# A change to a kernel

A Trainium2 kernel in raw Bass. Each change is traced through the code before it is run; then its result is given, and at the end why.

## The inputs

From the reference program:

~~~python
D_MODEL = 1024
BATCH = 1
SEQ = 256
DEPTH = 2
GRID_W = 64
CTX_LEN = 256
ROPE_BASE = 10000.0
EPS = 1e-6
N_MOD = 6
N_EVEN = (DEPTH + 1) // 2
N_ODD = DEPTH // 2
ATTN_BLK = 128
CONV_W = 4
CONV_PAD = (2, 1)
MLA_HEADS = 8
MLA_NOPE = 64
MLA_ROPE = 32
MLA_QK = MLA_NOPE + MLA_ROPE
MLA_V = 64
MLA_Q_RANK = 384
MLA_KV_RANK = 256
LRU_WIDTH = 512
LRU_BLOCKS = 8
LRU_BLOCK_DIM = LRU_WIDTH // LRU_BLOCKS
LRU_C = 8.0
AB_IN = MLA_Q_RANK + MLA_KV_RANK + MLA_ROPE + 2 * LRU_WIDTH
AB_OUT = MLA_HEADS * MLA_V + LRU_WIDTH
SWA_HEADS = 8
SWA_KV_HEADS = 2
SWA_HD = 64
WINDOW = 128
SSD_HEADS = 8
SSD_HD = 64
SSD_INNER = SSD_HEADS * SSD_HD
SSD_STATE = 128
SSD_GROUPS = 2
SSD_CHUNK = 128
SSD_CONV_DIM = SSD_INNER + 2 * SSD_GROUPS * SSD_STATE
CD_IN = SWA_HEADS * SWA_HD + 2 * SWA_KV_HEADS * SWA_HD + SSD_INNER + SSD_CONV_DIM + 2 * SSD_HEADS
CD_OUT = SWA_HEADS * SWA_HD + SSD_INNER
N_EXPERTS = 32
N_GROUPS = 4
EXPERTS_PER_GROUP = N_EXPERTS // N_GROUPS
TOP_K = 2
~~~

The reference program's inputs, by name, type and shape:

~~~text
x: float32 [1, 256, 1024]
c: float32 [1, 1024]
ctx: float32 [1, 256, 1024]
c_ctx: float32 [1024]
ada_w: float32 [2, 1024, 6144]
ada_b: float32 [2, 6144]
norm1_g: float32 [2, 1024]
norm2_g: float32 [2, 1024]
ab_w_in: float32 [1, 1024, 1696]
ab_w_out: float32 [1, 1024, 1024]
mla_q_norm_g: float32 [1, 384]
mla_w_q_up: float32 [1, 384, 768]
mla_kv_norm_g: float32 [1, 256]
mla_w_kv_up: float32 [1, 256, 1024]
mla_q_head_g: float32 [1, 96]
mla_k_head_g: float32 [1, 96]
lru_conv_w: float32 [1, 4, 512]
lru_conv_b: float32 [1, 512]
lru_w_a: float32 [1, 2, 8, 64, 64]
lru_b_a: float32 [1, 2, 512]
lru_w_x: float32 [1, 2, 8, 64, 64]
lru_b_x: float32 [1, 2, 512]
lru_lambda: float32 [1, 2, 512]
cd_w_in: float32 [1, 1024, 2320]
cd_w_out: float32 [1, 1024, 1024]
swa_q_head_g: float32 [1, 64]
swa_k_head_g: float32 [1, 64]
swa_sink: float32 [1, 8]
ssd_conv_w: float32 [1, 4, 1024]
ssd_conv_b: float32 [1, 1024]
ssd_a_log: float32 [1, 2, 8]
ssd_dt_bias: float32 [1, 2, 8]
ssd_d: float32 [1, 2, 8]
ssd_norm_g: float32 [1, 512]
router_w: float32 [1024, 32]
router_b: float32 [32]
moe_w_gate: float32 [2, 32, 1024, 512]
moe_w_up: float32 [2, 32, 1024, 512]
moe_w_down: float32 [2, 32, 512, 1024]
~~~

## The kernel

This version passes the check below. Parts that the changes do not touch are left out, as marked.

~~~python
import numpy as np
from contextlib import ExitStack
import concourse.bass as bass
from concourse import mybir
F32 = mybir.dt.float32
I32 = mybir.dt.int32
U32 = mybir.dt.uint32
ALU = mybir.AluOpType
ACT = mybir.ActivationFunctionType
AX = mybir.AxisListType
P = 128
D = 1024
KC = D // P
SEQ = 256
NT = 4
LT = SEQ // P
# ... lines 17 to 19 left out
BANK = 512
QR, KVR, RP = 384, 256, 32
NH, NOPE, QK, VD = 8, 64, 96, 64
# ... lines 23 to 27 left out
NE, NG, EPG, TOPK, DE = 32, 4, 8, 2, 512
MB = 32
MAXB = [(n * TOPK) // MB + NE for n in (2 * SEQ, SEQ)]
CB = P // MB
# ... lines 32 to 36 left out
        self.engine, self.sem, self.n = engine, sem, 0
    def step(self, ins):
        self.n += 1
        ins.then_inc(self.sem, 1)
        self.engine.wait_ge(self.sem, self.n)
# ... lines 42 to 46 left out
def cut(region, offset, *dims):
    n = int(np.prod(dims))
    flat = region[:, offset:offset + n]
    if len(dims) == 1:
        return flat
    names = "abcd"[:len(dims)]
    spec = f"p ({' '.join(names)}) -> p {' '.join(names)}"
    return flat.rearrange(spec, **{k: v for k, v in zip(names[1:], dims[1:])})
class Core:
    def __init__(self, nc, ctx, ins, outs):
# ... lines 57 to 63 left out
        self.ht_flat = sb("ht", NT * D)
        self.scr = sb("scratch", 15360)
        self.x = cut(self.x_flat, 0, NT, D)
        self.h = cut(self.h_flat, 0, NT, D)
        self.ht = cut(self.ht_flat, 0, KC, T)
        self.ident = sb("ident", P)
# ... lines 70 to 75 left out
        self.ps = [ctx.enter_context(nc.psum_tensor(f"bank{b}", [P, BANK], F32)) for b in range(8)]
        self.mod = nc.dram_tensor("mod", [2, 2 * NMOD * D], F32).ap()
        self.sorted_out = nc.dram_tensor("sorted_out", [(MAXB[0] + 1) * MB, D], F32).ap()
        self.act_chain = Chain(nc.scalar, self.sem("act_chain"))
        self.dve_chain = Chain(nc.vector, self.sem("dve_chain"))
        self.pool_chain = Chain(nc.gpsimd, self.sem("pool_chain"))
        self.stage_sems = []
    def sem(self, name):
        self.n_sem += 1
        handle = self.nc.alloc_semaphore(name=f"{name}_{self.n_sem}")
        self.stage_sems.append(handle)
        return handle
# ... lines 88 to 91 left out
    def bank(self, b, *dims):
        return cut(self.ps[b], 0, *dims)
    def hold_clock(self, out, n):
        width = out.shape[1] // P
        for _ in range(n):
            self.nc.tensor.matmul(out.rearrange("p (a f) -> p a f", f=P), self.ident[:],
                                  self.ident[:].unsqueeze(1).to_broadcast([P, width, P]), start=True, stop=True, skip_group_check=True)
class Modulation:
# ... lines 100 to 116 left out
        step, v = self.c.dve_chain.step, self.c.nc.vector
# ... lines 118 to 121 left out
    def load_weights(self, engine, a, done):
        layer, ch = self.chunks[a]
        w = self.c.i["ada_w"].rearrange("l (p k) m -> p l k m", k=KC)[:, layer]
        engine.dma_start(self.ring[a % len(self.ring)], w[:, :, ch * BANK:(ch + 1) * BANK]).then_inc(done, 16)
    def load_half_slot(self, engine, a, done):
        layer, ch = self.chunks[a]
        slot, half = ch // 2, a % 2
# ... lines 129 to 133 left out
        w, half = self.half_slot(a), a % 2
# ... lines 135 to 144 left out
    def load_tables(self, engine, done):
        i, Q = self.c.i, self.Q
        for q in range(Q):
# ... lines 148 to 152 left out
            for pair in range(len(self.scales) // 2):
                layer, ch = self.chunks[self.scales[2 * pair]]
                src = i[f"norm{ch // 6 + 1}_g"][layer].rearrange("(ch q n) -> q ch n", q=Q, n=P)[q]
                engine.dma_start(self.rows_of(self.gain, q, 2 * pair, 2 * pair + 2), src.partition_broadcast(2)).then_inc(done, 16)
    def product(self, a, bank, part=0):
# ... lines 158 to 163 left out
    def finish(self, a, bank, done, part=0):
        v = self.c.nc.vector
        row = self.bias[:, a * P:(a + 1) * P]
        last = v.tensor_tensor(row, self.c.ps[bank][:, part * P:part * P + P], row, ALU.add)
# ... lines 168 to 179 left out
def first_stage(c, md, first_chunk, other_chunks):
# ... lines 181 to 198 left out
    streams = [(c.ident[:], i["ident"]), (c.x[:, 0:LT, :], i["x"].rearrange("b (t p) d -> p (b t) d", p=P)),
# ... lines 200 to 204 left out
        c.sem(x) for x in ("ada_product", "ada_rows_copied", "ada_rows_turned", "shift_columns", "scale_columns"))
# ... lines 206 to 208 left out
    rows = cut(c.ring[0], 0, md.n, P)
    eps_set, means, roots, scaled, turned = (c.sem(x) for x in ("eps_set", "square_means", "roots_ready", "rows_scaled", "x_turned"))
# ... lines 211 to 221 left out
    with nc.Block() as block:
        @block.sync
        def _(sp):
            sp.dma_start(cond[:, 0, :], i["c"].rearrange("b (p k) -> p (b k)", k=KC)).then_inc(cond_in, 16)
            sp.dma_start(cond[:, 1, :], i["c_ctx"].rearrange("(p k) -> p k", k=KC)).then_inc(cond_in, 16)
            for a in range(md.n):
                md.load_half_slot(sp, a, w_in[a])
            sp.wait_ge(rows_t, 1)
            first_chunk(sp)
            other_chunks(sp)
        @block.scalar
        def _(act):
            for dst, src in streams + vectors:
                act.dma_start(dst, src).then_inc(loaded, 16)
            act.wait_ge(cond_in, 32)
            nc.scalar.activation(md.silu[:, :, :], cond[:, :, :], ACT.Silu).then_inc(cond_ready, 1)
            act.wait_ge(eps_set, 1)
            nc.scalar.activation(c.stat[:, NT + 1:NT + 2], eps, ACT.Sqrt)
            act.wait_ge(loaded, n_setup)
            for s in range(2):
                for t in range(s * LT, (s + 1) * LT):
                    nc.scalar.activation(c.h[:, t, :], c.x[:, t, :], ACT.Square, scale=D ** -0.5, accum_out=ss[:, t:t + 1]).then_inc(means, 1)
                act.wait_ge(means, (s + 1) * LT)
                of_stream = ss[:, s * LT:(s + 1) * LT]
                nc.scalar.activation(of_stream, of_stream, ACT.Sqrt, bias=eps).then_inc(roots, 1)
            act.wait_ge(shift_ready, 1)
            act.wait_ge(scale_ready, 2)
            for s in range(2):
                for b in (0, 2):
                    act.wait_ge(turned, turned_count(s, b))
                    for k in (2 * b, 2 * b + 1):
                        nc.scalar.activation(c.ht[:, k, s * W:(s + 1) * W], c.bank(4 * (1 - s) + b, 2, W)[:, k % 2, :], ACT.Identity,
                                             bias=modcol[:, s, 0, k:k + 1], scale=modcol[:, s, 1, k:k + 1])
        @block.tensor
        def _(pe):
# ... lines 257 to 260 left out
            def turn_rows(a):
                pe.wait_ge(rows_out, a + 1)
                nc.tensor.matmul(c.ps[2][:, a * P:(a + 1) * P], rows[:, a, :], c.ident[:], start=True, stop=True,
                                 skip_group_check=True).then_inc(rows_turned, 1)
# ... lines 265 to 330 left out
def mod_row(c, stream, layer, slot, n=1):
    at = (layer * NMOD + slot) * D
    return c.mod[stream, at:at + n * D].partition_broadcast(P)
# ... lines 334 to 338 left out
    nc, step = c.nc, c.dve_chain.step
# ... lines 340 to 342 left out
    nc, step = c.nc, c.dve_chain.step
# ... lines 344 to 356 left out
def conv_channels(c, dst, src, m, w_cols, b_col, width, streams=2):
    nc, step = c.nc, c.dve_chain.step
# ... lines 359 to 367 left out
    nc, step = c.nc, c.dve_chain.step
# ... lines 369 to 378 left out
    nc, step = c.nc, c.dve_chain.step
# ... lines 380 to 407 left out
        self.sp = [c.scr[:, 15272 + 8 * j:15280 + 8 * j] for j in range(3)]
# ... lines 409 to 422 left out
def project_lru_stage(c, m, w_in, md, ada_in):
    nc, i = c.nc, c.i
    S = c.sem
    cb = c.cols_ab
    NB = 4
# ... lines 428 to 441 left out
        S(x) for x in ("log_a_ready", "tanh_ready", "a_ready", "root_in_ready", "root_ready", "lru_gate_gelu"))
# ... lines 443 to 451 left out
    with nc.Block() as block:
        @block.sync
        def _(sp):
            for d in range(2):
                for g, name in enumerate(("lru_w_a", "lru_w_x")):
                    for half in range(2):
                        src = i[name][0, d].rearrange("(j two) r q -> two r j q", two=2)[half]
                        at = 64 * (half ^ g)
                        sp.dma_start(m.wg[64 * half:64 * half + 64, d, :, at:at + 64], src).then_inc(gates_in, 16)
            sp.wait_ge(product, 4)
            load_chunk(c, sp, i["ab_w_in"], w_in, CHUNKS_AB, 3)
            sp.wait_ge(cleared, 16 * len(parts))
            sp.dma_start(m.wq, i["mla_w_q_up"].rearrange("o (k p) n -> p (o k) n", p=P)).then_inc(up_in, 16)
            sp.dma_start(m.wkv, i["mla_w_kv_up"].rearrange("o (k p) n -> p (o k) n", p=P)).then_inc(up_in, 16)
            sp.wait_ge(product, 8)
            md.load_weights(sp, 0, ada_in[0])
            sp.wait_ge(scaled_in, 1)
            md.load_weights(sp, 1, ada_in[1])
        @block.gpsimd
        def _(pool):
            zero_pads(c, m.xrp, 4)
            pool.sem_inc(pads, 1)
            none, rows = c.scr[:, 10144:10144 + D], c.sorted_out.shape[0]
            nc.gpsimd.memset(none, 0.0).then_inc(zeros, 1)
            pool.wait_ge(zeros, 1)
            for r in parts:
                n = min(P, rows - r)
                pool.dma_start(c.sorted_out[r:r + n, :], none[0:n, :]).then_inc(cleared, 16)
            pool.wait_ge(cleared, 16 * len(parts))
        @block.tensor
        def _(pe):
# ... lines 483 to 498 left out
            def gates(n):
# ... lines 500 to 502 left out
                for g in range(2):
                    for half in range(2):
                        rows, to = slice(64 * half, 64 * half + 64), slice(64 * (half ^ g), 64 * (half ^ g) + 64)
# ... lines 506 to 520 left out
        def _(act):
# ... lines 522 to 528 left out
            for n in range(8):
# ... lines 530 to 537 left out
                if n % 2:
                    t = n // 2
                    act.wait_ge(out_v, t + 1)
                    rows = c.ps[(4 + t) % NB][:, 0:QR]
# ... lines 542 to 561 left out
            for t in range(NT):
                u = by_vector[-1] + 1 + t
                copy_out(u)
                latent, turned = (c.ps[u % NB][:, 0:KVR], c.ps[u % NB][:, KVR:KVR + RP])
# ... lines 566 to 635 left out
def mla_stage(c, m, md, ada_in, used, next_chunks):
    nc, i = c.nc, c.i
    S = c.sem
    lat_mean, lat_root, lat_norm, lat_turned, cq_t, ckv_t = (
        S(x) for x in ("latent_mean", "latent_root", "latent_normed", "latent_turned", "cq_turned_copied", "ckv_turned_copied"))
    up_squared, gains_set = S("up_squared"), S("gain_columns_set")
    up, up_out, mean_r, root_r, head_ready, head_turned, head_copied = (
        S(x) for x in ("up_product", "up_copied", "head_mean", "head_root", "head_ready", "head_turned", "head_t_copied"))
    query_turned = S("query_latent_turned")
    small_in, preset, tables_in, columns = S("mla_small_in"), S("mod_tables_preset"), S("mod_tables_in"), S("cond_columns")
# ... lines 646 to 649 left out
    rows = [w.rearrange("p (h f) -> p h f", h=NH) for w in m.work]
# ... lines 651 to 663 left out
        def _(sp):
            sp.dma_start(m.qg, row_bcast(i["mla_q_head_g"])).then_inc(small_in, 16)
            sp.dma_start(m.kg, row_bcast(i["mla_k_head_g"])).then_inc(small_in, 16)
            sp.dma_start(m.rope_flat, i["rope_ab"]).then_inc(small_in, 16)
            for j, name in enumerate(("mla_q_head_g", "mla_k_head_g")):
                col = i[name].rearrange("o (f one) -> (o f) one", one=1)
                sp.dma_start(m.gain_cols[0:NOPE, 2 * j:2 * j + 1], col[0:NOPE]).then_inc(small_in, 16)
                sp.dma_start(m.gain_cols[0:QK, 2 * j + 1:2 * j + 2], col).then_inc(small_in, 16)
            for a in range(2, md.n):
                if a >= R:
                    sp.wait_ge(ada_product, a - R + 1)
                md.load_weights(sp, a, ada_in[a % R])
            for load, freed in zip(next_chunks, (md.n - 3, md.n - 2, md.n)):
                sp.wait_ge(ada_product, freed)
                load(sp)
        @block.gpsimd
        def _(pool):
            for j in range(2):
                nc.gpsimd.memset(m.gain_cols[NOPE:QK, 2 * j:2 * j + 1], 1.0).then_inc(gains_set, 1)
                pool.wait_ge(gains_set, j + 1)
            md.preset_tables(preset)
            pool.wait_ge(preset, 2)
            md.load_tables(pool, tables_in)
            nc.clear_and_free_semaphores(used)
# ... lines 688 to 845 left out
def attention_stage(c, units, q_of, k_of, v_of, scale, dst_t, p, pt, sink=None, mask=None, sp_work=None, sp_end=None, md=None, out=None, store_rows=None, ada_in=None, freed=None, norm=None):
# ... lines 847 to 849 left out
    scored, masked, nmax_r, exp_r, p_ready, turned, pt_ready, product, out_r = (
        c.sem(x) for x in ("scored", "masked", "negative_max", "exp_done", "probs_ready", "probs_turned", "probs_t_copied", "pv_product", "attn_copied"))
# ... lines 852 to 868 left out
    with nc.Block() as block:
        @block.sync
        def _(sp):
            if store_rows:
                store_rows(sp)
            if out:
                out.load_gates(sp)
            load_tables(c, moe, sp)
            if md:
                R = len(md.ring)
                sp.wait_ge(ada_product, 1)
                md.load_weights(sp, R, ada_in[0])
            if sp_work:
                sp_work(sp)
            if freed:
                products, load = freed
                sp.wait_ge(out_product, products)
                load(sp)
            if md:
                for a in range(R + 1, md.n):
                    sp.wait_ge(ada_product, a - R + 1)
                    md.load_weights(sp, a, ada_in[a % R])
                sp.wait_ge(ada_done, md.n)
                md.store(sp, stored)
                if sp_end:
                    sp_end(sp)
                sp.wait_ge(stored, 16 * md.Q * len(md.segments))
        @block.gpsimd
        def _(pool):
            if md:
                md.preset_tables(preset)
                pool.wait_ge(preset, 2)
                md.load_tables(pool, tables_in)
# ... lines 902 to 989 left out
        def _(dve):
            step = c.dve_chain.step
            def maximum(u):
                h, t, k0 = units[u]
                dve.wait_ge(scored, u + 1)
# ... lines 995 to 1020 left out
            for u in range(n):
# ... lines 1022 to 1034 left out
                if u % 2:
# ... lines 1036 to 1040 left out
                    if j in out_after:
                        if out_before(j) == 0:
                            dve.wait_ge(out.gate_in, 16 * len(out.streams))
# ... lines 1044 to 1048 left out
RING = 3
YB = 4
class Output:
    def __init__(self, c, layer, tiles, after, left, wo, halves, gates_at, tmps_at, wo_in):
        self.c, self.layer, self.wo, self.halves, self.wo_in = c, layer, wo, halves, wo_in
        self.units = [(t, q) for t in tiles for q in range(2)]
        self.after, self.left = after, left
        self.gate_in = c.sem("out_gate_in")
        self.streams = sorted({t // LT for t in tiles})
        self.gates = [c.scr[:, gates_at + s * D:gates_at + (s + 1) * D] for s in self.streams]
        self.tmps = [c.scr[:, at:at + BANK] for at in tmps_at]
    def load_gates(self, engine):
        for s in self.streams:
            engine.dma_start(self.gates[s], mod_row(self.c, s, self.layer, 2)).then_inc(self.gate_in, 16)
# ... lines 1063 to 1068 left out
    def add(self, u, bank, tmp):
        (t, q), c, v = self.units[u], self.c, self.c.nc.vector
        cols = slice(q * BANK, (q + 1) * BANK)
        c.dve_chain.step(v.tensor_tensor(tmp, c.ps[bank][:], self.gates[t // LT][:, cols], ALU.mult))
        return v.tensor_tensor(c.x[:, t, cols], c.x[:, t, cols], tmp, ALU.add)
class MoE:
    def __init__(self, c, layer):
# ... lines 1076 to 1089 stand in the diff
        self.rw = cut(c.scr, 0, KC, NE)
        self.rb = c.scr[:, 256:288]
        self.count = c.scr[:, 288:320]
        self.before = cut(c.scr, 320, 2, P)
# ... lines 1094 to 1110 left out
        self.prior, self.spare = c.scr[:, 1960:1992], c.scr[:, 1992:2024]
        self.nb_col, self.key_col, self.prior_col, self.e_col, self.place_col, self.back_col = (c.scr[:, j:j + 1] for j in range(1950, 1956))
        self.modcol = cut(c.scr, 3024 if layer else 1868, 2, 2, KC)
        self.stack = c.scr[:, 1900:1932]
        self.steps = c.scr[:, 1932:1932 + nt * P // MB]
# ... lines 1116 to 1122 stand in the diff
            self.pick = cut(c.scr, 128, nt, MB)
            self.w_wide, self.match = (c.scr[:, at:at + TOPK * nt * P] for at in (1216, 1728))
            self.spread, self.gated, self.gate_rows = (c.scr[:, at:at + D // CB] for at in (2240, 2496, 2752))
            self.slot_col = c.scr[:, 3008:3009]
            self.cur, self.cur_first = (cut(c.scr, at, 2, nt) for at in (3012, 3016))
            self.sum_banks = [[c.ps[4 + 2 * t + half] for half in range(2)] for t in range(nt)]
# ... lines 1129 to 1133 left out
        self.xt = cut(c.scr, 576, KC, MB)
# ... lines 1135 to 1140 left out
        self.spare_down = {RING + a: (place, c.sem(f"spare_down_in{a}")) for a, place in enumerate(places[:1 + layer])}
        self.semaphores += [done for _, done in self.spare_down.values()]
        self.pair = cut(c.scr, 4096, NT, 2, D)
        self.gate = [c.ht[:, 0:4, s * LT * P:(s + 1) * LT * P] for s in range(2)]
def output_front_stage(c, m, tiles, ahead, out, sp_work):
    nc, nt = c.nc, m.nt
    S = c.sem
    product, taken = S("out_product"), S("out_added")
    means, roots, scaled, turned, ht_ready, ht_odd, h_ready = (
        S(x) for x in ("square_means", "roots_ready", "rows_scaled", "x_turned", "ht_ready", "ht_odd", "h_ready"))
    part_logits, part_copied, logits, scored, chosen, ranked, stacked = (
# ... lines 1152 to 1158 stand in the diff
        ahead_rows, ahead_col, places = c.ps[4][:, 0:NE], c.ps[5][0:NE, 0:1], c.bank(6, 3, NE)
    streams = range(nt // LT)
    last_stream = nt // LT - 1
    ss, rest = m.sum_sq, [t for t in tiles if t >= ahead]
    W = LT * P
    left_units = [out.units[u] for u, _ in out.left]
# ... lines 1165 to 1170 stand in the diff
            sp_work(sp)
            sp.wait_ge(product, left)
            load_matrix(c, m, sp, 1, 1, "moe_w_gate")
            if m.layer == 0:
# ... lines 1175 to 1198 stand in the diff
                if t >= first_tile:
                    act.wait_ge(taken, 2 * (t - first_tile) + 2)
# ... lines 1201 to 1203 left out
            def evict(s, banks):
                for b in banks:
                    act.wait_ge(turned, 4 * s + b + 1)
# ... lines 1207 to 1210 left out
            act.wait_ge(m.cols_in, 16 * len(streams))
# ... lines 1212 to 1217 left out
            for s in streams:
                act.wait_ge(part_logits, s + 1)
# ... lines 1220 to 1225 stand in the diff
                s = t // LT
                pe.wait_ge(scaled, t + 1)
                for b in range(4):
                    if s > 0 and t % LT == 0:
                        pe.wait_ge(ht_ready, 4 * (s - 1) + b + 1)
                    for k in (2 * b, 2 * b + 1):
                        last = nc.tensor.transpose(c.bank(4 + b, 2, LT, P)[:, k % 2, t % LT, :], c.h[:, t, k::KC], c.ident[:])
                    if t % LT == LT - 1:
                        last.then_inc(turned, 1)
            def part_product(s):
# ... lines 1236 to 1240 left out
                for i in range(KC // CB):
                    for q in range(CB):
                        k = q * (KC // CB) + i
                        last = nc.tensor.matmul(c.ps[3 * s][MB * q:MB * q + MB, 0:W], m.rw[:, k, :], c.ht[:, k, s * W:(s + 1) * W],
                                                start=i == 0, stop=i == KC // CB - 1)
                last.then_inc(part_logits, 1)
            for n, (t, q) in enumerate(left_units):
                out.product(out.left[n][0], (n + 1) % 4, out.left[n][1]).then_inc(product, 1)
                if n == (0 if last_stream else left - 1):
                    for ready in range(min(LT, first_tile)):
# ... lines 1251 to 1255 left out
            pe.wait_ge(m.small_in, 64)
# ... lines 1257 to 1261 left out
            c.hold_clock(c.ps[3][:], 1)
            part_product(last_stream)
            pe.wait_ge(stacked, 1)
            for s in streams:
                pe.wait_ge(part_copied, s + 1)
# ... lines 1267 to 1274 stand in the diff
            else:
                pe.wait_ge(scored, 1)
                c.hold_clock(c.ps[7][:], 6)
            rank, prior, every = c.bank(2, 16, NE), m.before[:, 0, :], m.before[:, 1, :]
            c.hold_clock(c.ps[0][:] if m.summed else c.ps[7][:], 4)
            if m.summed:
                c.hold_clock(c.ps[0][:, 0:2 * P], 1)
            pe.wait_ge(chosen, 1)
            nc.tensor.matmul(rank[:, 0:nt + 1, :], prior, m.oh_and_none, start=True, stop=False)
            for t in range(nt):
                last = nc.tensor.matmul(rank[:, t + 1:nt + 1, :], every, m.oh[:, t:t + 1, :].to_broadcast([P, nt - t, NE]),
                                        start=False, stop=t == nt - 1)
            last.then_inc(ranked, 1)
            if m.summed:
                pe.wait_ge(weights_ready, 1)
                for k in range(TOPK):
                    for t in tiles:
                        nc.tensor.matmul(c.bank(3, TOPK, nt, P)[:, k, t, :], c.wsel[:, k * NT + t:k * NT + t + 1].to_broadcast([P, P]), c.ident[:],
                                         start=True, stop=True)
            spare = c.ps[1][:, 2 * P:4 * P] if m.summed else c.ps[7][:]
            c.hold_clock(spare, 1 if m.summed else 2)
            pe.wait_ge(compared, 1)
            nc.tensor.matmul(ahead_rows, m.before[0:NE, 1, :], m.ahead[0:NE, :], start=True, stop=True)
            nc.tensor.matmul(ahead_col, m.ahead[0:NE, :], m.before[0:NE, 1, 0:1], start=True, stop=True).then_inc(load_ranks, 1)
            pe.wait_ge(h_ready, nt)
            pe.wait_ge(picked, 1)
            last = gather_rows(c, m, m.pick_0, range(early))
            if early == nt:
                last.then_inc(gathered, 1)
            pe.wait_ge(placed, 1)
            nc.tensor.matmul(places, m.before[0:NE, 1, :], m.sums[0:NE, :, :], start=True, stop=True).then_inc(sums_ready, 1)
            if early < nt:
                gather_rows(c, m, m.pick_0, range(early, nt)).then_inc(gathered, 1)
            if early < nt:
                c.hold_clock(spare[:, 0:2 * P], 1)
            else:
                pe.wait_ge(first_turned, 1)
                c.hold_clock(c.ps[0][:], 1)
            pe.wait_ge(bounds_out, 1)
            m.first_end = pe.value_load(c.bound[0:1, 1:2], min_val=1, max_val=MAXB[m.layer])
        @block.vector
        def _(dve):
# ... lines 1317 to 1324 left out
            v.tensor_reduce(m.stack, c.ident[:].rearrange("p (q e) -> p e q", e=MB), AX.X, ALU.add).then_inc(stacked, 1)
            dve.wait_ge(m.small_in, 64)
# ... lines 1327 to 1348 left out
            dve.wait_ge(out.gate_in, 16 * len(streams))
# ... lines 1350 to 1356 left out
            dve.wait_ge(m.cols_in, 16 * len(streams))
            for b in (1, 3):
                dve.wait_ge(turned, 4 * last_stream + b + 1)
# ... lines 1360 to 1363 left out
            dve.wait_ge(scored, 1)
# ... lines 1365 to 1420 left out
            if early == nt:
                dve.wait_ge(gathered, 1)
                turn_gathered(c, m).then_inc(first_turned, 1)
# ... lines 1424 to 1434 left out
def load_matrix(c, m, sp, e, j, name):
    at = slice(e, e + 1) if isinstance(e, int) else bass.ds(e, 1)
    if name == "moe_w_down":
        dst, src, done = m.down[j], c.i[name].rearrange("l e (p k) n -> l p e (k n)", k=DE // P), m.down_in[j]
    else:
        dst, src, done = m.gu[j][:, int(name == "moe_w_up")], c.i[name].rearrange("l e (p k) n -> l p e (k n)", k=KC), m.gu_in[j]
    sp.dma_start(dst.rearrange("p k n -> p (k n)"), src[m.layer][:, at, :].rearrange("p e n -> p (e n)")).then_inc(done, 16)
def load_half(c, m, sp, e, j, name, half, done):
    at = slice(e, e + 1) if isinstance(e, int) else bass.ds(e, 1)
    dst, k = (m.down[j], DE // P) if name == "moe_w_down" else (m.gu[j][:, int(name == "moe_w_up")], KC)
    n = dst.shape[2]
    src = c.i[name].rearrange("l e (p k) n -> l p e (k n)", k=k)[m.layer][:, at, half * k // 2 * n:(half + 1) * k // 2 * n]
    sp.dma_start(dst[:, half * k // 2:(half + 1) * k // 2, :].rearrange("p k n -> p (k n)"), src.rearrange("p e n -> p (e n)")).then_inc(done, 16)
# ... lines 1448 to 1453 left out
    for half in range(2):
# ... lines 1455 to 1460 left out
def load_gate_up(c, m, sp, e, j):
    load_matrix(c, m, sp, e, j, "moe_w_gate")
    load_matrix(c, m, sp, e, j, "moe_w_up")
# ... lines 1464 to 1472 stand in the diff
        sp.dma_start(m.modcol[:, s], c.mod[s, at:at + 2 * D].rearrange("(a p k) -> p a k", a=2, k=KC)).then_inc(m.cols_in, 16)
    load_router(c, m, sp)
    if m.summed:
        for q in range(CB):
            at = (m.layer * NMOD + 5) * D + q * (D // CB)
            sp.dma_start(m.gate_rows[MB * q:MB * q + MB, :], c.mod[0, at:at + D // CB].partition_broadcast(MB)).then_inc(m.gate_in, 16)
def load_router(c, m, sp):
    sp.dma_start(m.rw, c.i["router_w"].rearrange("(p k) e -> p k e", k=KC)).then_inc(m.small_in, 16)
    sp.dma_start(m.rb, c.i["router_b"].partition_broadcast(P)).then_inc(m.small_in, 16)
# ... lines 1482 to 1495 stand in the diff
                                c.bank(2, 16, NE)[:, 0:nt, :], ALU.mult, ALU.add))
    step(v.tensor_tensor(m.pairs, m.chosen, m.rank[:, 0:nt, :].unsqueeze(1).to_broadcast([P, TOPK, nt, NE]), ALU.mult))
    step(v.tensor_reduce(m.cur, m.pairs, AX.X, ALU.add))
    if m.summed:
# ... lines 1500 to 1502 left out
def experts_stage(c, m, used=()):
    nc, nt = c.nc, m.nt
    S = c.sem
    gathered, xt_ready, gu_first, gu_product, silu_r, hm_ready, hmt_ready, y_product, y_copied = (
        S(x) for x in ("rows_gathered", "rows_turned", "gate_up_first_half", "gate_up_product", "silu_ready", "hidden_ready", "hidden_turned",
                       "down_product", "block_out_copied"))
# ... lines 1509 to 1513 left out
    FQ, DQ = DE // CB, D // CB
# ... lines 1515 to 1520 left out
    with nc.Block() as block:
        @block.sync
        def _(sp):
            spare = range(RING, RING + len(m.spare_down))
# ... lines 1525 to 1561 left out
            for s in range(nt // LT):
                sp.dma_start(m.gate[s], mod_row(c, s, m.layer, 5).rearrange("p (k n) -> p k n", n=LT * P)).then_inc(m.gate_in, 16)
        if used:
            @block.gpsimd
            def _(pool):
                nc.clear_and_free_semaphores(list(used))
        @block.tensor
        def _(pe):
            def gather():
                gather_rows(c, m, m.pick, range(nt)).then_inc(gathered, 1)
# ... lines 1572 to 1578 stand in the diff
                    down_loads = rounds * 16
                place_0, place_last = (isinstance(e, int) and e == at for at in (0, NE - 1))
                first = 0 if place_0 else bound(pe, e, 0, last_block - 1)
                end = m.first_end if place_0 else bound(pe, e + 1, 1, last_block)
                gu_loads = rounds * 32 + 32 if j or isinstance(rounds, int) and rounds == 0 else rounds * 32 + 64
                gu_waits = [(w, 32) for w in m.last_gu_in] if place_last else [(m.gu_in[j], gu_loads), None]
                down_waits = [(w, 16) for w in m.last_down_in] if place_last else [(down_in, down_loads), None]
# ... lines 1586 to 1653 left out
        def _(dve):
# ... lines 1655 to 1661 left out
            def pick(n):
# ... lines 1663 to 1683 left out
def experts_sum_stage(c, m, out):
    nc, nt = c.nc, m.nt
    S = c.sem
    gathered, xt_ready, gu_first, gu_product, silu_r, hm_ready, hmt_ready, y_product = (
        S(x) for x in ("rows_gathered", "rows_turned", "gate_up_first_half", "gate_up_product", "silu_ready", "hidden_ready", "hidden_turned", "down_product"))
# ... lines 1689 to 1694 left out
    FQ, DQ = DE // CB, D // CB
# ... lines 1696 to 1701 left out
    with nc.Block() as block:
        @block.sync
        def _(sp):
            spare = range(RING, RING + len(m.spare_down))
# ... lines 1706 to 1750 left out
        def _(pe):
            def gather():
                gather_rows(c, m, m.pick, range(nt)).then_inc(gathered, 1)
# ... lines 1754 to 1759 left out
            def add_block(n, stop, slots=False):
# ... lines 1761 to 1764 left out
                for turn in range(2):
                    if turn:
                        pe.wait_ge(half_added, n)
                    for q in range(CB):
                        t = (q + turn) % 2
                        last = nc.tensor.matmul(m.sum_banks[t][q // 2][:, q % 2 * DQ:(q % 2 + 1) * DQ], m.spread[MB * q:MB * q + MB, t * P:(t + 1) * P],
                                                m.gated[MB * q:MB * q + MB, :], start=False, stop=stop and turn == 1, skip_group_check=True)
                    last.then_inc(added if turn else half_added, 1)
# ... lines 1773 to 1779 stand in the diff
                    down_loads = rounds * 16
# ... lines 1781 to 1783 left out
                gu_loads = rounds * 32 + 32 if j or isinstance(rounds, int) and rounds == 0 else rounds * 32 + 64
                gu_waits = [(w, 32) for w in m.last_gu_in] if place_last else [(m.gu_in[j], gu_loads), None]
                down_waits = [(w, 16) for w in m.last_down_in] if place_last else [(down_in, down_loads), None]
# ... lines 1787 to 1825 left out
        def _(act):
            act.wait_ge(slots_known, 1)
            nc.scalar.activation(m.w_wide, c.ps[3][:], ACT.Copy).then_inc(weights_wide, 1)
            n = total(act)
            with act.Fori(0, n) as b:
                act.wait_ge(gu_product, b + 1)
                nc.scalar.activation(m.sg, c.ps[1][:, 0:FQ], ACT.Silu).then_inc(silu_r, 1)
            act.wait_ge(added, n + 1)
            for t in range(nt):
                nc.scalar.activation(c.x[:, t, BANK:D], m.sum_banks[t][1][:], ACT.Copy).then_inc(copied[t], 1)
        @block.vector
        def _(dve):
# ... lines 1838 to 1845 left out
            def pick(n):
# ... lines 1847 to 1849 left out
                v.tensor_tensor(m.pick, m.hit[:, 0], m.hit[:, 1], ALU.add).then_inc(picked, 1)
# ... lines 1851 to 1916 left out
        self.sp = [cut(c.scr, o + 128 + 64 * j, NT, 2 * SH) for j in range(3)]
# ... lines 1918 to 1940 left out
def combine_project_ssd_stage(c, mo, m, prefetch, w_in, load_wo, used):
    nc, i = c.nc, c.i
    S = c.sem
    QUERY, XBC, GATE = 4, 6, 14
    TILE_ORDER = (0, 1, QUERY, 2, 3, QUERY + 1)
    tiles, streams = range(NT), range(NT // LT)
# ... lines 1947 to 1950 left out
    cols_in, eps_set, means, roots, scaled, turned, act_evicted, dve_evicted = (
        S(x) for x in ("mod_columns_in", "eps_set", "square_means", "roots_ready", "rows_scaled", "x_turned", "ht_even", "ht_odd"))
# ... lines 1953 to 1958 left out
        S(x) for x in ("xs_turned", "xs_copied", "cumulated", "cb_product", "cb_masked", "row_broadcast", "exponent_ready", "decay_ready",
                       "mixer_ready", "pair_done", "y_done"))
    y_mean, y_root, y_sq, consts = S("y_mean"), S("y_root"), S("y_squares"), S("ones_set")
    kb_ready, to_end_ready, xdt_end, b_turned, b_copied, state_product, state_out, c_ready = (
        S(x) for x in ("kb_ready", "decay_to_end", "inputs_to_end", "b_turned", "b_copied", "state_product", "state_copied", "c_scaled"))
# ... lines 1964 to 1966 left out
        S(x) for x in ("head_mean", "head_root", "head_ready", "head_turned", "head_t_copied", "queries_copied"))
# ... lines 1968 to 2000 left out
        def _(sp):
            row = (mo.layer + 1) * NMOD * D
            for s in streams:
                sp.dma_start(modcol[:, s], c.mod[s, row:row + 2 * D].rearrange("(a p k) -> p a k", a=2, k=KC)).then_inc(cols_in, 16)
            for t in tiles:
                sp.wait_ge(gathered[t], 32)
            prefetch(sp)
            sp.dma_start(m.bias, i["ssd_dt_bias"].rearrange("o d h -> o (d h)")[0].partition_broadcast(P)).then_inc(steps_in, 16)
            sp.dma_start(m.alog, i["ssd_a_log"].rearrange("o d h -> o (d h)")[0].partition_broadcast(P)).then_inc(steps_in, 16)
            loads = [(m.tri, i["tri"].rearrange("p (a b) -> p a b", a=4)), (m.far, i["far"].rearrange("p (a b) -> p a b", a=2)),
                     (m.d2_flat, i["ssd_d"].rearrange("o d h -> o (d h)")[0].partition_broadcast(P)),
                     (m.qg, row_bcast(i["swa_q_head_g"])), (m.kg, row_bcast(i["swa_k_head_g"])), (m.rope_flat, i["rope_cd"]),
                     (m.sink, row_bcast(i["swa_sink"]))]
            sp.wait_ge(added, NT)
            for dst, src in loads:
                sp.dma_start(dst, src).then_inc(side, 16)
            sp.wait_ge(product, done(QUERY - 1))
            load_cd_chunk(c, sp, w_in, 3)
            sp.wait_ge(product, XBC)
            load_cd_chunk(c, sp, w_in, 4)
            sp.wait_ge(side, SMALL)
            sp.wait_ge(product, GATE + 4)
            load_wo(sp)
        @block.gpsimd
        def _(pool):
            for t in tiles:
                for k in range(TOPK):
                    pool.indirect_dma_start(mo.pair[:, t, k, :], None, c.sorted_out,
                                            bass.IndirectOffsetOnAxis(ap=c.slot[:, k * NT + t:k * NT + t + 1], axis=0)
                                            ).then_inc(gathered[t], 16)
            pool.wait_ge(added, LT)
            zero_pads(c, m.xbp, 8)
            pool.sem_inc(pads, 1)
            nc.gpsimd.memset(m.ones, 1.0).then_inc(consts, 1)
            nc.gpsimd.memset(m.eps, EPS).then_inc(consts, 1)
            nc.clear_and_free_semaphores(used)
            for n in range(NS):
                h, d = head_of(n)
                pool.wait_ge(e_exp, n + 1)
                nc.gpsimd.tensor_tensor(m.e[n % 6][:, LT, :], m.e[n % 6][:, LT, :], m.u[:, 6 + h // (SH // 2), 0:SEQ], ALU.mult).then_inc(c_ready, 1)
# ... lines 2041 to 2460 left out
def program(nc, ins, outs):
    with ExitStack() as ctx:
# ... lines 2463 to 2467 left out
        last = Modulation(c, [(1, 2, Modulation.CH)], [(c.ring[0], j * KC * BANK) for j in (0, 2, 1)],
                          c.ring[1][:, 8192:9984], c.ring[1][:, 9984:10240])
        everyone = range(NT)
        mo = MoE(c, 0)
# ... lines 2472 to 2481 left out
        used = c.done_semaphores([*mo.semaphores, *late_in])
# ... lines 2483 to 2487 left out
        after = {NH // 2 * (u // 2 + 1) + 2 + u % 2: (u, range(KC)) for u in range(2 * (NT - 1))}
        out = Output(c, 0, everyone, after, [(u, range(KC)) for u in range(2 * (NT - 1), 2 * NT)], m.wo, (m.attn_t, m.gr), 9120, (1344, 3072), wo_in)
        units = [(h, t, 0 if t < LT else LT) for t in everyone for h in range(NH)]
        attention_stage(c, units, lambda h, t: m.qt[0:QK, h, t * P:(t + 1) * P], lambda h: m.kt[0:QK, h, :],
# ... lines 2492 to 2498 stand in the diff
        experts_stage(c, mo, used)
# ... lines 2500 to 2503 left out
        done_moe, mo = mo, MoE(c, 1)
# ... lines 2505 to 2508 left out
        combine_project_ssd_stage(c, done_moe, m, first_chunks, w_in, load_wo, c.done_semaphores([*w_in, wo_in, *mo.semaphores]))
# ... lines 2510 to 2515 left out
        after = {0: (2, scan_half), 1: (3, scan_half), 2: (0, scan_half), 3: (1, scan_half), 5: (0, attn_half), 6: (1, attn_half)}
# ... lines 2517 to 2520 left out
        attention_stage(c, units, lambda h, t: m.qt[half_of(h), h // 2, t * P:(t + 1) * P], lambda h: m.kt[half_of(h), h // (NH // KVH), :],
                        lambda h, k: m.kv[:, k, KVH * HD + h // (NH // KVH) * HD:KVH * HD + (h // (NH // KVH) + 1) * HD],
                        HD ** -0.5, m.attn_t, m.p, m.pt, sink=m.sink, mask=lambda t: (1 - t, m.far[:, t, :]), sp_work=loads, out=out,
# ... lines 2524 to 2530 stand in the diff
INPUTS = ["x", "c", "ctx", "c_ctx", "ada_w", "ada_b", "norm1_g", "norm2_g", "ab_w_in", "ab_w_out", "mla_q_norm_g",
# ... lines 2532 to 2534 left out
          "router_w", "router_b", "moe_w_gate", "moe_w_up", "moe_w_down"]
# ... lines 2536 to 2566 left out
~~~

## The check

Each version is built for the chip and then run in the instruction-level simulator with its race detector on. The run must end, and the outputs must be finite and agree with the reference within bounds. A version can fail by a data race, a semaphore race, a deadlock, NaN or inf, wrong values, a read of memory that it has not written, or a refusal by the build. The simulator fills memory that was never written with NaN and refuses most reads of bytes that still belong to an earlier tile.

## Change 1, to the kernel above

~~~diff
--- before.py
+++ after.py
@@ -1076,14 +1076,13 @@
         self.layer = layer
         self.nt = nt = NT if layer == 0 else LT
         self.small_in = c.sem("router_in")
-        self.rows_in = c.sem("mod_rows_in")
         self.gate_in = c.sem("expert_gate_in")
         self.cols_in = c.sem("mod_columns_in")
         self.sum_sq, self.eps, self.loaded = c.stat[:, 40:44], c.stat[:, 44:45], c.stat[:, 45:46]
         self.gu_in = [c.sem(f"gate_up_in{j}") for j in range(RING)]
         self.down_in = [c.sem(f"down_in{j}") for j in range(RING)]
         self.last_gu_in, self.last_down_in = ([c.sem(f"last_{name}_{half}_in") for half in ("first", "second")] for name in ("gate_up", "down"))
-        self.semaphores = [self.small_in, self.rows_in, self.gate_in, self.cols_in, *self.gu_in, *self.down_in, *self.last_gu_in, *self.last_down_in]
+        self.semaphores = [self.small_in, self.gate_in, self.cols_in, *self.gu_in, *self.down_in, *self.last_gu_in, *self.last_down_in]
         slots = (c.ring[0], c.ring[1], c.scr[:, 3072:])
         self.gu = [cut(s, 0, 2, KC, DE) for s in slots]
         self.down = [cut(s, 2 * KC * DE, DE // P, D) for s in slots]
@@ -1116,7 +1115,6 @@
         self.part = c.scr[:, 2448:2448 + T]
         self.pairs = cut(c.scr, 2448, 2, nt, NE)
         self.over = cut(c.scr, 2448, NE, nt * P // MB)
-        self.rows = [cut(c.scr, 15360 - 2 * D * (nt // LT - s), 2, D) for s in range(nt // LT)]
         self.summed = layer == 1
         if self.summed:
             self.hit = cut(c.scr, 0, 2, nt, MB)
@@ -1152,7 +1150,7 @@
         S(x) for x in ("part_logits", "part_copied", "router_logits", "router_scores", "experts_chosen", "ranks", "ident_stacked"))
     compared, load_ranks, placed, sums_ready = (S(x) for x in ("loads_compared", "load_ranks", "experts_placed", "places_summed"))
     weights_ready, picked, gathered, bounds_out = (S(x) for x in ("row_weights_ready", "first_rows_picked", "first_rows_gathered", "bounds_written"))
-    early, first_turned = nt - nt // 4, S("first_rows_turned")
+    early, first_turned, rows_back = nt - nt // 4, S("first_rows_turned"), S("rows_turned_back")
     if m.summed:
         ahead_rows, ahead_col, places = c.ps[1][:, P:P + NE], c.ps[1][0:NE, P + 64:P + 65], c.bank(1, 3, NE)
     else:
@@ -1165,6 +1163,8 @@
     last_tile, first_tile, left = nt - 1, left_units[0][0], len(out.left)
     def spread(ap, n):
         return ap.unsqueeze(len(ap.shape)).to_broadcast([*ap.shape, n])
+    def back_banks(t):
+        return (4, 5) if t % LT == 0 else (6, 7)
     with nc.Block() as block:
         @block.sync
         def _(sp):
@@ -1175,24 +1175,12 @@
                 load_matrix(c, m, sp, 1, 1, "moe_w_up")
                 sp.wait_ge(taken, left)
                 load_gate_up(c, m, sp, 2, 2)
-                sp.wait_ge(h_ready, LT)
             else:
                 sp.wait_ge(taken, left)
-            load_half(c, m, sp, 2, 2, "moe_w_down", 0, m.down_in[2])
+                load_matrix(c, m, sp, 2, 2, "moe_w_down")
             sp.wait_ge(part_logits, len(streams))
+            sp.wait_ge(rows_back, nt)
             load_spare_down(c, m, sp, RING)
-            sp.wait_ge(h_ready, nt)
-            load_half(c, m, sp, 2, 2, "moe_w_down", 1, m.down_in[2])
-        @block.gpsimd
-        def _(pool):
-            step = c.pool_chain.step
-            pool.wait_ge(m.rows_in, 16 * len(streams))
-            for t in tiles:
-                g = m.rows[t // LT]
-                pool.wait_ge(turned, 4 * (t // LT) + 4)
-                step(nc.gpsimd.tensor_tensor(c.h[:, t, :], c.h[:, t, :], g[:, 1, :], ALU.mult))
-                nc.gpsimd.tensor_tensor(c.h[:, t, :], c.h[:, t, :], g[:, 0, :], ALU.add).then_inc(h_ready, 1)
-            pool.wait_ge(h_ready, nt)
         @block.scalar
         def _(act):
             def root(t):
@@ -1220,6 +1208,11 @@
                 nc.scalar.activation(m.part[:, s * W:(s + 1) * W], c.ps[3 * s][:, 0:W], ACT.Copy).then_inc(part_copied, 1)
             act.wait_ge(logits, 1)
             nc.scalar.activation(m.sc[:, 0:nt, :], c.bank(1, 16, NE)[:, 0:nt, :], ACT.Sigmoid).then_inc(scored, 1)
+            for t in tiles:
+                act.wait_ge(rows_back, t + 1)
+                for half in range(2):
+                    last = nc.scalar.activation(c.h[:, t, half * BANK:(half + 1) * BANK], c.ps[back_banks(t)[half]][:], ACT.Copy)
+                last.then_inc(h_ready, 1)
         @block.tensor
         def _(pe):
             def turn(t):
@@ -1267,8 +1260,15 @@
                 for t in range(s * LT, (s + 1) * LT):
                     last = nc.tensor.matmul(c.bank(1, 16, NE)[:, t, :], m.part[:, t * P:(t + 1) * P], m.stack, start=True, stop=True)
             last.then_inc(logits, 1)
+            for t in tiles:
+                if t >= LT:
+                    pe.wait_ge(h_ready, t - LT + 1)
+                for k in range(KC):
+                    last = nc.tensor.transpose(c.bank(back_banks(t)[k // 4], 4, P)[:, k % 4, :], c.ht[:, k, t * P:(t + 1) * P], c.ident[:])
+                last.then_inc(rows_back, 1)
             if m.summed:
                 for t in tiles:
+                    pe.wait_ge(h_ready, t + 1)
                     for half in range(2):
                         nc.tensor.matmul(m.sum_banks[t][half][:], c.ident[:], c.x[:, t, half * BANK:(half + 1) * BANK], start=True, stop=False,
                                          skip_group_check=True)
@@ -1464,9 +1464,6 @@
 def load_expert(c, m, sp, e, j):
     load_gate_up(c, m, sp, e, j)
     load_matrix(c, m, sp, e, j, "moe_w_down")
-def load_rows(c, m, sp):
-    for s in range(m.nt // LT):
-        sp.dma_start(m.rows[s].rearrange("p a b -> p (a b)"), mod_row(c, s, m.layer, 3, 2)).then_inc(m.rows_in, 16)
 def load_tables(c, m, sp):
     at = (m.layer * NMOD + 3) * D
     for s in range(m.nt // LT):
@@ -1482,14 +1479,14 @@
     sp.dma_start(m.count, c.i["count"]).then_inc(m.small_in, 16)
     sp.dma_start(m.before, c.i["before"].rearrange("p (a b) -> p a b", a=2)).then_inc(m.small_in, 16)
 def gather_rows(c, m, pick, tiles):
-    DQ = D // CB
     for t in tiles:
         for q in range(CB):
-            last = c.nc.tensor.matmul(c.ps[0][MB * q:MB * q + MB, 0:DQ], pick[:, t, :], c.h[:, t, q * DQ:(q + 1) * DQ],
+            last = c.nc.tensor.matmul(c.bank(0, KC, MB)[MB * q:MB * q + MB, :, :], pick[:, t, :],
+                                      c.h[:, t, :].rearrange("p (k d) -> p k d", k=KC)[:, :, q * MB:(q + 1) * MB],
                                       start=t == 0, stop=t == m.nt - 1)
     return last
 def turn_gathered(c, m):
-    return c.nc.vector.transpose(m.xt, c.bank(0, MB, KC).rearrange("p j k -> p k j"))
+    return c.nc.vector.transpose(m.xt, c.bank(0, KC, MB))
 def slots_of_rows(c, m):
     step, v, nt = c.dve_chain.step, c.nc.vector, m.nt
     step(v.scalar_tensor_tensor(m.rank[:, 0:nt, :], m.nb.unsqueeze(1).to_broadcast([P, nt, NE]), float(MB),
@@ -1572,7 +1569,7 @@
             def expert(e, j, rounds):
                 down, down_in = [m.down[j][:, k, :] for k in range(DE // P)], m.down_in[j]
                 if isinstance(rounds, int) and rounds == 0 or RING + j not in m.spare_down:
-                    down_loads = rounds * 16 + (32 if j == 2 else 16)
+                    down_loads = rounds * 16 + 16
                 elif isinstance(e, int) and e == RING + j:
                     (down, down_in), down_loads = m.spare_down[e], 32
                 else:
@@ -1773,7 +1770,7 @@
             def expert(e, j, rounds):
                 down, down_in = [m.down[j][:, k, :] for k in range(DE // P)], m.down_in[j]
                 if isinstance(rounds, int) and rounds == 0 or RING + j not in m.spare_down:
-                    down_loads = rounds * 16 + (32 if j == 2 else 16)
+                    down_loads = rounds * 16 + 16
                 elif isinstance(e, int) and e == RING + j:
                     (down, down_in), down_loads = m.spare_down[e], 32
                 else:
@@ -2492,7 +2489,7 @@
                         lambda h, k: m.v[:, k, h * VD:(h + 1) * VD], QK ** -0.5, m.attn_t, m.p, m.pt, sp_work=loads, sp_end=lambda sp: load_expert(c, mo, sp, 0, 0), md=last, out=out, store_rows=store_rows, ada_in=last_in,
                         norm=(mo, [(0, 2), (1, 4)], lambda t: c.h[:, t, :], len(units) - 3))
         def first_weights(sp):
-            load_rows(c, mo, sp)
+            load_matrix(c, mo, sp, 2, 2, "moe_w_down")
             load_matrix(c, mo, sp, 1, 1, "moe_w_down")
         used = c.done_semaphores([*mo.semaphores, wo_in, out.gate_in])
         output_front_stage(c, mo, everyone, 2, out, first_weights)
@@ -2524,7 +2521,6 @@
                         freed=(4, lambda sp: load_matrix(c, mo, sp, 1, 1, "moe_w_up")),
                         norm=(mo, [(0, 6)], lambda t: c.ht_flat[:, 3072:3072 + D], len(units) - 1))
         def first_weights(sp):
-            load_rows(c, mo, sp)
             load_matrix(c, mo, sp, 2, 2, "moe_w_up")
         output_front_stage(c, mo, range(LT), 1, out, first_weights)
         experts_sum_stage(c, mo, outs["out"])
~~~

### Trace

1. Hunks in order.
- `MoE.__init__`: the semaphore `rows_in` and the buffer views `self.rows` go away.
- `output_front_stage` header: adds semaphore `rows_back` and `back_banks(t)`, which is banks 4,5 for even t and 6,7 for odd t (LT = 2).
- SP: the half loads of expert 2's down matrix become one `load_matrix(c, m, sp, 2, 2, "moe_w_down")` in the `else` branch. A wait on `rows_back` is added before `load_spare_down`, and the waits on `h_ready` are dropped.
- The Pool block that modulated `c.h` is removed.
- ACT: after the sigmoid, copies the back banks into `c.h` and increments `h_ready` once per tile.
- PE: after `logits`, transposes `c.ht` into the back banks and increments `rows_back`. In the summed branch it waits for `h_ready`.
- `load_rows` is removed.
- `gather_rows` and `turn_gathered` use the layout (KC, MB) in bank 0.
- Both `expert` functions: `down_loads = rounds * 16 + 16`.
- `first_weights`: layer 0 loads expert 2's down matrix, and layer 1 loses `load_rows`.

2. Does each layer load `down[2]` exactly once, and does the count agree? Layer 0 loads it in `first_weights`; its `if m.layer == 0` branch no longer does. Layer 1 loads it in the `else` branch. One `load_matrix` adds 16, so round 0 waits for 0*16+16 = 16. Before, two halves gave 32. The counts agree.

3. Are the bytes free at the new load times? `slots[2]` is `c.scr[:, 3072:]`, and the down view begins 2*8*512 = 8192 further, at 11264, with length 4*1024, ending at 15360. Layer 0's old `rows` started at 15360 - 2*1024*2 = 11264 and ended at 15360, loaded by the same `load_rows` at the same place. The layer 0 output gates are 9120 to 11168 and the temporaries start at 1344 and 3072, all outside. In layer 1 the first half was already loaded after `taken`; the second half, 13312 to 15360, is where `rows` had been written earlier. The loads land on bytes that were being written by that time already.

4. Removed Pool block: which waits depended on it? SP's `h_ready` waits are gone. PE's `pe.wait_ge(h_ready, nt)` remains and ACT now supplies nt increments, one per tile. `rows_in` has no printed user left. No printed wait is orphaned.

5. Data layout. `turn` transposes `c.h[:, t, k::KC]`, so `ht[p, k, row]` holds feature p*8+k. Transposing back puts that feature at column k*128+p of `c.h`. `gather_rows` for q takes columns k*128 + 32q + j and writes a [32, 8, 32] result on partitions 32q to 32q+31, 256 fp32 columns, inside one 2 KiB bank. The operand shapes match. The 32×32 transpose then gives partition 32q+j, index k, slot: feature (32q+j)*8+k, which is the `(p k)` order of the weights. `c.ht` already carries shift and scale in its evictions, so the removed multiply and add are covered. The start flag at t == 0 and stop at the last t are unchanged in form.

6. Does the transpose loop deadlock with ACT? Layer 0, t = 0: transposes of k = 0..3 into bank 4 and k = 4..7 into bank 5, `rows_back` 1. t = 1: banks 6,7, `rows_back` 2. t = 2: waits `h_ready` ≥ 1, which ACT gives after tile 0; banks 4,5 reused, `rows_back` 3. t = 3: waits `h_ready` ≥ 2, then banks 6,7, `rows_back` 4. ACT needs `logits`, which PE increments before this loop, so it can proceed. There is no cycle, and the reuse of banks inside the loop is ordered.

7. Layer 1 after the loop: t = 0 uses banks 4,5 and t = 1 uses 6,7, exactly the `sum_banks`. Before writing them, PE waits with `pe.wait_ge(h_ready, t + 1)`. For t = 0 that is 1 and for t = 1 it is 2, each after ACT's second half copy. ACT's queue is strict FIFO, so the earlier half precedes it. That branch is guarded.

8. Layer 0 after the loop: does PE touch the back banks before ACT has emptied them? The printed branch is `pe.wait_ge(scored, 1)` and then `c.hold_clock(c.ps[7][:], 6)`. At that point PE has just issued the tile 3 transposes into banks 6 and 7. ACT increments `scored` with the sigmoid, before it begins any copy of `rows_back`; PE's own wait at t = 3 proves only `h_ready` ≥ 2. So `scored` ≥ 1 is already met and says nothing about tile 3. `back_banks(3)[1]` is bank 7, and ACT reads all of `c.ps[7]` after `rows_back` ≥ 4.

9. The order can be followed on the queues. PE: transposes of t = 3, increment to 4, then six matmuls over 512 columns of bank 7 with `start=True`, holding identity blocks. ACT: copy of bank 6, then copy of bank 7. Nothing in the printed lines makes the matmuls wait for `h_ready` ≥ 4; the first later wait of that kind is `pe.wait_ge(h_ready, nt)`, well after. The four matmuls of `c.hold_clock(c.ps[7][:] ...)` and the `spare` writes follow in the same bank. The Trainium skill's page on PSUM says TensorE writing a bank and quadrant while ScalarE reads it is a collision that nothing arbitrates. Here both cover all 128 partitions of bank 7, even the same bytes, unordered. The identity blocks would also replace features of tile 3 in columns 512 to 1023.

10. Remaining places, briefly. In layer 0 `ahead_rows` is in bank 4 and `ahead_col` in bank 5, written after `compared`. That comes from DVE and does not follow tile 2's ACT copies by any printed wait, so it is a second, less immediate overlap. `places` in bank 6 follows `pe.wait_ge(h_ready, nt)` and is ordered. For the spare down load, `sp.wait_ge(rows_back, nt)` follows PE's last reads of `c.ht`, so that is closed.

11. Weighing. The loads, counts, layout and layer 1 accumulators hold on the printed lines. The layer 0 `hold_clock` on bank 7 is unordered with ACT's copy of tile 3 on every schedule, and it is met in the first MoE front stage, before outputs can be compared. Wrong values would be the sequel; the race detector should stop first. The forecast is a data race on PSUM bank 7.

Verdict before the run: it fails with a data race (chance of passing: 4 in 100).

### Result

The version failed with a data race.

~~~text
PsumBankConflict: PSUM bank conflict (core 0): Activation READ(bank7) and the earlier PE WRITE(bank7) both use PSUM bank 7, partitions 0-31, and nothing orders them: the earlier instruction is PE instruction #1480 and engine Activation is only synchronized with PE instructions through #1470.
Prior Instruction I-3499 :  PE Matmult out=[dt.float32@bank7_set:[[512, 128], [1, 512]]] in=[dt.float32@sb_ident_set:[[128, 128], [0, 4], [1, 128]], dt.float32@sb_ident_set:[[128, 128], [1, 128]]] start_tensor_calc=True stop_tensor_calc=True tile_size=(128, 128) tile_position=(0, 0) 
Current Instruction I-3366 : ACT Activation out=[dt.float32@sb_h_set+3584:[[4096, 128], [1, 512]]] in=[dt.float32@bank7_set:[[512, 128], [1, 512]], 0, 1, 0] func=ActivationFunctionType.Copy  update:S[h_ready_125]++1
~~~

## Trying a fix

Steps 8 and 9 found it: PE instruction #1480 is the six-fold `hold_clock` writing `bank7`; Activation I-3366, tile 3's second copy into `c.h`, is synchronized only through #1470. PE needs `h_ready` at `nt` there; one wait also covers step 10's banks 4 and 5.

~~~diff
--- before.py
+++ after.py
@@ -1275,4 +1275,5 @@
             else:
                 pe.wait_ge(scored, 1)
+                pe.wait_ge(h_ready, nt)
                 c.hold_clock(c.ps[7][:], 6)
             rank, prior, every = c.bank(2, 16, NE), m.before[:, 0, :], m.before[:, 1, :]
~~~

The fourth `h_ready` rides on ACT's last copy, so every read of banks 4 to 7 precedes `hold_clock`, `ahead_rows` and `ahead_col`. ACT needs only `logits` and `rows_back`, both already issued by PE, so no cycle arises. Layer 1 keeps its own waits. The remaining risk is a fault hidden behind the first: the new gather layout, or the earlier down load in layer 1, against lines left out. A pass is likely. Chance of passing: 86 in 100.

The patched version passed the check.

The pass confirms that the added wait clears the reported conflict and that no other fault showed; the patched version was not run on a chip. The patch cures the fault. It gives up overlap between the clock-holding matmuls and ACT's copies. #1480 as "the six-fold" is unproven: if #1470 is the last transpose, it falls among the next four. "every read" is assured for ACT's copies; the DVE's reads rest on left-out lines.

## Why change 1 failed

The rule is on the Trainium skill's page on PSUM: a TensorE write at the same time as a ScalarE read in one bank and quadrant collides, unarbitrated. Before the change, the Pool block finished `c.h` in SBUF, and no printed ACT line of `output_front_stage` read bank 7 after `scored`. A run on a chip could end with an error or wrong data, and identity blocks could land in `c.h` (not run).

The trace in hindsight. The right cause was reached; steps 8 and 9 decided it. Recounts agree: 3072+8192 = 11264, gates 9120 to 11168, `down_loads` 0*16+16 = 16, and 8*32 = 256 columns.

Step 10's second overlap, `ahead_rows` and `ahead_col` in banks 4 and 5 against tile 2's copies, leans on DVE lines that are left out, and the message does not show it. In the patched version both matmuls follow the new `h_ready` wait of nt in PE's queue, so they are ordered after those copies whatever those lines hold.

The failing run stopped before the layout of step 5 could be judged. The patched version keeps the new bodies of `gather_rows` and `turn_gathered`, and its outputs agreed with the reference.

To carry over. When a change gives a PSUM bank a new reader, list the accesses that other engines make to the same bank and quadrants, clock-holding matmuls included, and check that each is ordered with the read. A write that comes later needs a wait, at it or earlier in its engine's queue, that is met only once the read has completed.
